# A change to a kernel

A Trainium2 kernel in Tile. Each change is traced through the code before it is run; then its result is given, and at the end why.

## The inputs

From the reference program:

~~~python
D_MODEL = 1024
BATCH = 1
SEQ = 256
DEPTH = 1
HEAD_DIM = 64
BLOCK = 128
DIL_PATTERNS = ((128, 1), (512, 4), (2048, 16))
N_DIL_GROUPS = 3
DIL_HEADS_PER_GROUP = 8
DIL_HEADS = N_DIL_GROUPS * DIL_HEADS_PER_GROUP
DIL_WIDTH = DIL_HEADS * HEAD_DIM
DIL_MERGED = DIL_HEADS_PER_GROUP * HEAD_DIM
SWA_WINDOW = 128
SWA_Q_HEADS = 16
SWA_KV_HEADS = 2
SWA_Q_WIDTH = SWA_Q_HEADS * HEAD_DIM
SWA_KV_WIDTH = SWA_KV_HEADS * HEAD_DIM
IN_WIDTHS = (DIL_WIDTH, DIL_WIDTH, DIL_WIDTH, SWA_Q_WIDTH, SWA_KV_WIDTH, SWA_KV_WIDTH, D_MODEL, D_MODEL)
IN_WIDTH = sum(IN_WIDTHS)
MOE_GROUPS = 4
EXPERTS_PER_GROUP = 8
N_EXPERTS = MOE_GROUPS * EXPERTS_PER_GROUP
TOP_K = 2
D_EXPERT = 512
RMS_EPS = 1e-6
kernel_name = 'hybrid_dilated_swa_sink_hiermoe_block'
_drawn_inputs = setup_inputs
def setup_inputs(seed: int = 0) -> dict:
    key = jax.random.key(seed)
    ks = jax.random.split(key, 20)
    f32 = jnp.float32
    def nrm(k, shape, fan_in):
        return jax.random.normal(k, shape, f32) * (fan_in ** -0.5)
    return {
        'x': jax.random.normal(ks[0], (BATCH, SEQ, D_MODEL), f32),
        'g_mix': 1.0 + 0.05 * jax.random.normal(ks[1], (DEPTH, D_MODEL), f32),
        'w_in': nrm(ks[2], (DEPTH, D_MODEL, IN_WIDTH), D_MODEL),
        'sinks': jax.random.normal(ks[3], (DEPTH, SWA_Q_HEADS), f32),
        'w_br_dil': nrm(ks[4], (DEPTH, DIL_MERGED, D_MODEL), DIL_MERGED),
        'w_br_swa': nrm(ks[5], (DEPTH, SWA_Q_WIDTH, D_MODEL), SWA_Q_WIDTH),
        'w_out': nrm(ks[6], (DEPTH, D_MODEL, D_MODEL), D_MODEL),
        'g_ffn': 1.0 + 0.05 * jax.random.normal(ks[7], (DEPTH, D_MODEL), f32),
        'w_group': nrm(ks[8], (DEPTH, D_MODEL, MOE_GROUPS), D_MODEL),
        'b_group': 0.01 * jax.random.normal(ks[9], (DEPTH, MOE_GROUPS), f32),
        'w_router': nrm(ks[10], (DEPTH, D_MODEL, N_EXPERTS), D_MODEL),
        'b_router': 0.01 * jax.random.normal(ks[11], (DEPTH, N_EXPERTS), f32),
        'w_e_gate': nrm(ks[12], (DEPTH, N_EXPERTS, D_MODEL, D_EXPERT), D_MODEL),
        'w_e_up': nrm(ks[13], (DEPTH, N_EXPERTS, D_MODEL, D_EXPERT), D_MODEL),
        'w_e_down': nrm(ks[14], (DEPTH, N_EXPERTS, D_EXPERT, D_MODEL), D_EXPERT),
        'g_final': 1.0 + 0.05 * jax.random.normal(ks[15], (D_MODEL,), f32),
    }
def setup_inputs(seed=0):
    import zlib
    import numpy as np
    out = dict(_drawn_inputs(seed))
    spreads = {}
    factors = {'b_group': 6.28, 'b_router': 3.94}
    for name, (base, spread) in spreads.items():
        noise = np.random.default_rng([zlib.crc32(name.encode()), seed]).standard_normal(out[name].shape)
        drawn = base * np.exp(spread * noise) if base else spread * noise
        out[name] = __import__('jax').numpy.asarray(drawn.astype(out[name].dtype))
    for name, factor in factors.items():
        out[name] = (out[name] * factor).astype(out[name].dtype)
    return out
~~~

## The kernel

This version passes the check below. Parts that the changes do not touch are left out, as marked.

~~~python
from contextlib import ExitStack
import numpy as np
import concourse.bass as bass
import concourse.tile as tile
from concourse import mybir
from concourse._compat import with_exitstack
F32 = mybir.dt.float32
F32R = mybir.dt.float32r
I32 = mybir.dt.int32
U32 = mybir.dt.uint32
AF = mybir.ActivationFunctionType
ALU = mybir.AluOpType
AX = mybir.AxisListType
P = 128
T = 256
D = 1024
NT = T // P
NK = D // P
EPS = 1e-6
NE = 32
NG = 4
HID = 512
CAP = 32
REP = P // CAP
DIL_UNITS = (1, 4, 16)
DIL_BACK = (128, 128, 128)
O_QD, O_KD, O_VD, O_QS, O_KS, O_VS, O_GD, O_GS = 0, 1536, 3072, 4608, 5632, 5760, 5888, 6912
BIG = 1e30
WARM = 6
def _constants():
    p = np.arange(P)[:, None]
    c = np.arange(2 * P)[None, :]
    d1 = p + P - c
    def dist(delta, unit, back, ratio):
        ok = (delta >= 0) & (delta % unit == 0) & (delta <= back * unit)
        return np.where(ok, delta * ratio, BIG)
    ratio = [2.0 ** (-8.0 * g / 3.0) for g in range(3)]
    cols = []
    for h in range(2):
        tok = 4 * (p % 64) + 2 * h + p // 64
        cols.append(dist(tok - (4 * (c % 64) + c // 64), DIL_UNITS[0], DIL_BACK[0], ratio[0]))
        for g in (1, 2):
            cols.append(dist(4 * (p % 64 - c[:, :64]), DIL_UNITS[g], DIL_BACK[g], ratio[g]))
    cols.append(dist(d1, 1, 127, 1.0))
    big = np.concatenate(cols, axis=1)
    ident = np.eye(P)
    tri = (p < np.arange(P)[None, :]).astype(np.float64)
    count = np.tile(np.arange(1, CAP + 1)[None, :], (P, 1))
    eidx = np.tile(np.arange(NE)[None, :], (P, 1))
    gwt = np.tile(BIG * np.array([4.0, 3.0, 2.0, 1.0])[None, :], (P, 1))
    half = np.arange(P) // 64
    qd = np.stack([-0.125 / _sig_dil(2 * a + half) for a in range(4)], axis=1)
    qs = np.stack([-0.125 / _sig_swa(2 * a + half) for a in range(8)], axis=1)
    small = np.concatenate([ident, tri, count, eidx, gwt, qd, qs], axis=1)
    return small.astype(np.float32), big.astype(np.float32)
def _sig_dil(i):
    return 2.0 ** (-(i + 1) / 3.0)
def _sig_swa(h):
    return 2.0 ** (-(h + 1) / 2.0)
C_ID, C_TRI, C_CNT, C_EIX, C_GWT, C_QD, C_QS = 0, 128, 256, 288, 320, 324, 328
C_SMALL = 336
C_DIL = 768
C_BIG = 1024
@with_exitstack
def tile_hybrid_block(
    ctx: ExitStack,
    tc: tile.TileContext,
    x, g_mix, w_in, w_kvs, sinks, w_br_dil, w_br_swa, w_out, g_ffn, w_group, b_group,
    w_router, b_router, w_e_gu, w_e_down, g_final, c_small, c_big, out,
):
    nc = tc.nc
    x, out = x[0], out[0]
    w_group, w_router = w_group[0], w_router[0]
    sb = ctx.enter_context(tc.tile_pool(name="sb", bufs=1))
    ps = ctx.enter_context(tc.tile_pool(name="ps", bufs=1, space=bass.MemoryType.PSUM))
    V, A, PE, SP = nc.vector, nc.scalar, nc.tensor, nc.sync
    def slot(i, shape, name, dt=F32):
        return sb.tile(shape, dt, tag=f"s{i}", name=name)
    quad = [ps.tile([P, 512], F32, tag=f"quad{g}", name=f"quad{g}") for g in range(4)]
    def bank(tag, shape, name):
        return ps.tile(shape, F32, tag=tag, name=name)
    def by_class(ap):
        return ap.rearrange("p (c j) -> p c j", c=4)
    def in_order(ap):
        return ap.rearrange("p (j c) -> p c j", c=4)
    ordered = [False]
    def mm(o, lhsT, rhs, start, stop):
        i = PE.matmul(o, lhsT, rhs, start=start, stop=stop, skip_group_check=True)
        if ordered[0]:
            tc.keep_in_program_order(i)
        return i
    def turn128(o, src):
        i = PE.transpose(o, src, ident)
        if ordered[0]:
            tc.keep_in_program_order(i)
    xt = slot(0, [P, NT, D], "xt")
    cs = sb.tile([P, C_SMALL], F32, tag="cs", name="cs")
    ident = cs[:, C_ID:C_ID + P]
    grow = sb.tile([8, P], F32, tag="ct1", name="grow")
    frow = sb.tile([8, P], F32, tag="ct0", name="frow")
    SP.dma_start(xt[:, 0, :], x[0:P])
    A.dma_start(ident, c_small[:, C_ID:C_ID + P])
    SP.dma_start(xt[:, 1, :], x[P:T])
    A.dma_start(grow, g_mix[0].rearrange("(k p) -> k p", p=P))
    warm = sb.tile([P, 2], F32, tag="warm", name="warm")
    nc.gpsimd.memset(warm[:, 0:1], 1.0)
    nc.gpsimd.memset(warm[:, 1:2], EPS)
    eps = warm[:, 1:2]
    wout = sb.tile([P, 1], F32, tag="wout", name="wout")
    A.activation(wout, warm[:, 0:1], AF.Sqrt)
    spin = slot(24, [P, T], "spin")
    V.memset(spin[:, 0:T], 0.0)
    spun = bank("V", [P, 512], "spun")
    for _ in range(WARM):
        mm(spun[:, 0:T], spin[:, 0:P], spin[:, 0:T], True, True)
    class Stream:
        def __init__(self, items):
            self.items, self.tiles, self.n, self.free = items, {}, 0, [16, 17, 18, 19]
        def load(self):
            if self.n >= len(self.items):
                return
            src, nk, ncol = self.items[self.n]
            s = self.free.pop(0)
            t = slot(s, [P, 4, 512], f"w{self.n}")
            step = 2 if self.n == 0 else nk
            for j in range(0, nk, step):
                SP.dma_start(t[:, j:j + step, :ncol], src[:, j:j + step, :])
            self.tiles[self.n] = (t, s)
            self.n += 1
    units = []
    items = []
    def unit(src, nk, ncol, kind, arg=None):
        first = len(items)
        for k0 in range(0, nk, 4):
            items.append((src[k0 // 4], 4, ncol))
        units.append(dict(first=first, nk=nk, ncol=ncol, kind=kind, arg=arg))
# ... lines 137 to 154 left out
    for _ in range(4):
        stream.load()
    SP.dma_start(cs[:, P:], c_small[:, P:])
    SP.dma_start(frow, g_ffn[0].rearrange("(k c) -> k c", c=P))
    cb = slot(9, [P, C_DIL], "cb")
    SP.dma_start(cb, c_big[:, 0:C_DIL])
    s24 = slot(24, [P, 2048], "pps")
    pps = s24[:, 0:1536].rearrange("p (i c) -> p i c", i=2)
    far = s24[:, 1536:1792]
    SP.dma_start(far, c_big[:, C_DIL:])
    sink = sb.tile([P, 16], F32, tag="sink", name="sink")
    SP.dma_start(sink, sinks[0:1, :].to_broadcast([P, 16]))
    wr = sb.tile([P, NK, NG + NE], F32, tag="ct1", name="wr")
    with nc.allow_non_contiguous_dma(reason="router weights: rows of 16 and 128 bytes, once"):
        for k2 in range(4):
            rows = slice(k2 * 256, (k2 + 1) * 256)
            SP.dma_start(wr[:, 2 * k2:2 * k2 + 2, 0:NG], w_group[rows, :].rearrange("(r p) c -> p r c", r=2))
            SP.dma_start(wr[:, 2 * k2:2 * k2 + 2, NG:], w_router[rows, :].rearrange("(r p) c -> p r c", r=2))
    rb = sb.tile([P, NG + NE], F32, tag="rb", name="rb")
    SP.dma_start(rb[:, 0:NG], b_group[0:1, :].to_broadcast([P, NG]))
    SP.dma_start(rb[:, NG:], b_router[0:1, :].to_broadcast([P, NE]))
    conv_next = [0, 0]
    wtiles = {}
    wslot = {}
    def convert(order=lambda i: i):
        u, kp = conv_next
        if u >= len(units):
            return
        un = units[u]
        n, half = un["first"] + kp // 2, kp % 2
        while stream.n <= n:
            stream.load()
        raw, s = stream.tiles[n]
        nk = 2
        ncol = un["ncol"]
# ... lines 190 to 192 left out
        r = raw[:, 2 * half:2 * half + nk, :ncol]
        order(A.copy(w[:, 0, :, :ncol], r))
        order(V.tensor_tensor(
            out=w[:, 1, :, :ncol], in0=r, in1=w[:, 0, :, :ncol].bitcast(F32), op=ALU.subtract))
# ... lines 197 to 213 left out
    def sm(name, shape, dt=F32):
        return sb.tile(shape, dt, tag=name, name=name)
    def rstd_of(dst, ssq):
        A.activation(dst, ssq, AF.Sqrt, scale=1.0 / D, bias=eps)
        V.reciprocal(dst, dst)
# ... lines 219 to 221 left out
    diag = sb.tile([P, 1024], F32, tag="PT", name="diag")
    hT_hi = slot(2, [P, NK, T], "hT_hi", F32R)
    hT_lo = slot(3, [P, NK, T], "hT_lo", F32R)
    pin = tc.keep_in_program_order
# ... lines 226 to 229 left out
        pin(V.tensor_tensor_reduce(out=ht[:, t, 512:D], in0=xt[:, t, 512:D], in1=xt[:, t, 512:D], scale=1.0,
                                   scalar=0.0, op0=ALU.mult, op1=ALU.add, accum_out=ssq[:, t, 1:2]))
# ... lines 232 to 235 left out
        pin(V.tensor_tensor(out=ssq[:, t, 0:1], in0=ssq[:, t, 0:1], in1=ssq[:, t, 1:2], op=ALU.add))
# ... lines 237 to 239 left out
    def turn(k):
        for t in range(NT):
            mm(hps[k][:, t * P:(t + 1) * P], xt[:, t, k * P:(k + 1) * P], diag[:, t * P:(t + 1) * P], True, True)
# ... lines 243 to 264 left out
    vst = sb.tile([P, 2, P], F32, tag="yl", name="vs")
# ... lines 266 to 268 left out
    late, gates, mixed = {}, [], {}
    bankn = [0]
    def acc():
        bankn[0] ^= 1
        return bank(f"A{bankn[0]}", [P, 512], f"acc{acc.n}")
    acc.n = 0
    def three(o, a_hi, a_lo, b_hi, b_lo, start, stop):
        mm(o, a_hi, b_hi, start, False)
        mm(o, a_lo, b_hi, False, False)
        mm(o, a_hi, b_lo, False, stop)
    freed = []
    flip = [0]
    def copy_any(dst, src):
        flip[0] ^= 1
        if flip[0]:
            V.tensor_copy(dst, src)
        else:
            A.copy(dst, src)
    def evac(un, half, o):
# ... lines 288 to 291 left out
        elif kind == "kvs":
            vT = sb.tile([P, T], F32, tag="ct0", name="vT")
# ... lines 294 to 349 left out
        elif kind == "brs":
            if half == 0:
                mixed[arg] = (sb.tile([P, 2, 4, T], F32R, tag="PT", name="mixed0") if arg == 0
# ... lines 353 to 410 left out
    def softmax(pt_, parts, sinkcols=None):
        n = len(parts)
        nm = sb.tile([P, 4], F32, tag=f"nm{softmax.n % 2}", name=f"nm{softmax.n}")
        den = sb.tile([P, 4], F32, tag=f"den{softmax.n % 2}", name=f"den{softmax.n}")
# ... lines 415 to 417 left out
        for i, (s, dist, scale, init) in enumerate(parts):
# ... lines 419 to 425 left out
        if sinkcols is not None:
            es = sb.tile([P, 4], F32, tag="es", name=f"es{softmax.n}")
# ... lines 428 to 436 left out
    nsink = sm("nsink", [P, 16])
    V.tensor_scalar(nsink, sink, -1.0, None, op0=ALU.mult)
    turnedp = sb.tile([P, 2, 768], F32, tag="PT", name="pT")
    more = slot(20, [P, 2048], "pT2")[:, 0:1536].rearrange("p (i c) -> p i c", i=2)
    turned4 = [turnedp[:, 0, :], turnedp[:, 1, :], more[:, 0, :], more[:, 1, :]]
    def swa_pair(a):
        kv = a // 4
        sc = quad[2 * (a % 2):2 * (a % 2) + 2]
        for b in range(2):
            for t in range(NT):
                n = P * (t + 1)
                q, o = qs[b][:, a, t * P:(t + 1) * P], sc[b][:, T * t:T * t + n]
                mm(o, q, kx[:, kv, 0:n], True, False)
                mm(o, q, kxl[:, kv, 0:n], False, True)
        pp = pps[:, a % 2, :]
        parts = []
        for b in range(2):
            h = 2 * a + b
            parts.append((sc[b][:, 0:P], far[:, P:T], _sig_swa(h), nsink[:, h:h + 1]))
            parts.append((sc[b][:, T:2 * T], far, _sig_swa(h), nsink[:, h:h + 1]))
        softmax(pp, parts, sink[:, 2 * a:2 * a + 2])
        yield
        pT = turnedp[:, a % 2, :]
        for b in range(2):
            tp = bank("T", [P, 512], f"stp{a}_{b}")
            for j in range(3):
                PE.transpose(tp[:, j * P:(j + 1) * P], pp[:, 384 * b + j * P:384 * b + (j + 1) * P], ident)
            copy_any(pT[:, 384 * b:384 * b + 384], tp[:, 0:384])
            yield
        o = bank("V", [P, 512], f"spv{a}")
        for b in range(2):
            r = slice(64 * b, 64 * b + 64)
            mm(o[r, 0:T], vs[0][:, 64 * kv:64 * kv + 64], pT[:, 384 * b:384 * b + T], True, False)
        for b in range(2):
            r = slice(64 * b, 64 * b + 64)
            mm(o[r, P:T], vs[1][:, 64 * kv:64 * kv + 64], pT[:, 384 * b + T:384 * b + 384], False, True)
        ys_hi, ys_lo = late["ys_hi"], late["ys_lo"]
        hi, lo, on = by_class(ys_hi[:, a, :]), by_class(ys_lo[:, a, :]), in_order(o[:, 0:T])
        A.copy(hi, on)
        V.tensor_tensor(out=lo, in0=on, in1=hi.bitcast(F32), op=ALU.subtract)
        yield
    def dil_slot(i):
        a, b = i // 2, i % 2
        r = slice(64 * b, 64 * b + 64)
        sc = quad[2 * (i % 2):2 * (i % 2) + 2]
        for h in range(2):
            q = qa[:, b, a, h * P:(h + 1) * P]
            mm(sc[h][:, 0:T], q, ka[:, b, a, :], True, False)
            mm(sc[h][:, 0:T], q, kal[:, b, a, :], False, True)
        for h in range(2):
            for g in (1, 2):
                for cc in range(2):
                    cl = slice(P * h + 64 * cc, P * h + 64 * cc + 64)
                    mm(sc[h][64 * cc:64 * cc + 64, 192 + 64 * g:256 + 64 * g], qk[g][r, 0, a, cl], qk[g][r, 1, a, cl],
                       True, True)
        pp = pps[:, i % 2, :]
        softmax(pp, [(sc[h][:, 0:384], cb[:, 384 * h:384 * h + 384], _sig_dil(i), BIG) for h in range(2)])
        yield
        pT = turned4[i % 4]
        for j in range(3):
            tp = bank("T", [P, 512], f"dtp{i}_{j}")
            for h in range(2):
                PE.transpose(tp[:, h * P:(h + 1) * P], pp[:, 384 * h + j * P:384 * h + (j + 1) * P], ident)
            copy_any(pT[:, T * j:T * j + T], tp[:, 0:T])
            yield
        if b == 0:
            return
        o = bank("V", [P, 512], f"dpv{a}")
        two = [(slice(64 * j, 64 * j + 64), slice(64 * (2 * a + j), 64 * (2 * a + j) + 64), turned4[(2 * a + j) % 4])
               for j in range(2)]
        for t in range(NT):
            for r, hc, pT in two:
                mm(o[r, 0:T], vd[t][:, 0, hc], pT[:, T * t:T * t + T], t == 0, False)
        for c in range(4):
            cl = slice(64 * c, 64 * c + 64)
            for r, hc, pT in two:
                mm(o[r, cl], vd[c // 2][:, 1 + c % 2, hc], pT[:, 2 * T + 64 * c:2 * T + 64 * c + 64], False, c == 3)
        A.copy(yd[:, 0, a, :], o[:, 0:T])
        V.tensor_tensor(out=yd[:, 1, a, :], in0=o[:, 0:T], in1=yd[:, 0, a, :].bitcast(F32), op=ALU.subtract)
        yield
    def pipelined(gens, parts):
        gens = list(gens)
        n = len(gens)
        for i in range(n + 2):
            if i < n:
                next(gens[i])
                yield
            mid = gens[i - 1] if 0 < i <= n else None
            if mid:
                next(mid)
                yield
            if i >= 2:
                for _ in gens[i - 2]:
                    yield
            if mid:
                for _ in range(parts - 1):
                    next(mid)
                    yield
    def interleave(main, side, ratio):
        credit = 0.0
        live = True
        for _ in main:
            credit += ratio
            while live and credit >= 1.0:
                credit -= 1.0
                live = next(side, "end") != "end"
        while live:
            live = next(side, "end") != "end"
    def steps_of(kinds):
        for u, un in enumerate(units):
            if un["kind"] in kinds:
                yield from unit_steps(u)
    chunk_items = []
    for e in range(NE):
        for k2 in range(4):
            chunk_items.append((e, 0, k2))
        for h in range(2):
            chunk_items.append((e, 1, h))
    ring = []
    chunks = {}
    nchunk = [0]
    def fill(t, e, what, i):
        if what == 0:
            SP.dma_start(t, w_e_gu[e, i].rearrange("p u r c -> p (u r c)"))
        else:
            parts = 2 if (e, i) == (NE - 1, 1) else 1
            n = 2 // parts
            for j in range(parts):
                SP.dma_start(
                    t[:, 1024 * n * j:1024 * n * (j + 1)],
                    w_e_down[e, i, :, n * j:n * (j + 1), :].rearrange("p c o -> p (c o)"))
    def next_slot(name):
        nchunk[0] += 1
        return slot(ring[(nchunk[0] - 1) % len(ring)], [P, 2048], name)
    def release(*slots):
        for s in slots:
            ring.append(s)
            prefetch(1)
    def prefetch(n):
        for _ in range(n):
            m = nchunk[0]
            if m >= len(chunk_items):
                return
            e, what, i = chunk_items[m]
            t = next_slot(f"ew{m}")
            fill(t, e, what, i)
            chunks[(e, what, i)] = t
    rs2 = sm("rs2", [P, 2])
    ss2 = sm("ss2", [P, 2, 4])
    gate = sm("gate", [P, NT, NE])
    asg = sm("asg", [P, NT, NE])
    pos = sm("pos", [P, NT, NE])
    rt = {}
    spare = [0]
    def room(n):
        spare[0] += n
        return late["ws"][:, 1536 + spare[0] - n:1536 + spare[0]]
    def route_piece(t, k):
        x2 = late["x2"]
        tp = bank("TV"[k % 2], [P, 512], f"xtp{t}_{k}")
        junk = sb.tile([P, T], F32, tag="yl", name=f"junk{t}_{k}")
        A.activation(junk, late["x"][:, t, T * k:T * k + T], AF.Square, accum_out=ss2[:, t, k:k + 1])
        for r in range(2):
            turn128(tp[:, r * P:(r + 1) * P], x2[:, t, 2 * k + r, :])
        if t == 0:
            xT = sb.tile([P, T], F32, tag=("ct0", "yh")[k % 2], name=f"x2T{t}_{k}")
        else:
            xT = late["ws"][:, 512 + T * k:512 + T * k + T]
        V.tensor_copy(xT, tp[:, 0:T])
        rt["x2T", t, k] = xT
    def route_logits(t, k):
        xT = rt["x2T", t, k]
        for r in range(2):
            rt["last"] = mm(quad[t][:, 0:NG + NE], xT[:, r * P:(r + 1) * P], wr[:, 2 * k + r, :],
                            k + r == 0, k + r == 4)
    def route_rstd(t):
        V.tensor_reduce(ss2[:, t, 0:1], ss2[:, t, :], axis=AX.X, op=ALU.add)
        rstd_of(rs2[:, t:t + 1], ss2[:, t, 0:1])
    def route_pick(t):
        lg = room(NG + NE)
        V.scalar_tensor_tensor(out=lg, in0=quad[t][:, 0:NG + NE], scalar=rs2[:, t:t + 1], in1=rb,
                               op0=ALU.mult, op1=ALU.add)
        gm = room(8)
        oh = room(8)
        V.tensor_reduce(gm[:, 0:1], lg[:, 0:NG], axis=AX.X, op=ALU.max)
        V.scalar_tensor_tensor(out=oh[:, 0:4], in0=lg[:, 0:NG], scalar=gm[:, 0:1], in1=cs[:, C_GWT:C_GWT + 4],
                               op0=ALU.is_ge, op1=ALU.mult)
        V.tensor_reduce(gm[:, 1:2], oh[:, 0:4], axis=AX.X, op=ALU.max)
        me = room(NE)
        V.scalar_tensor_tensor(
            out=me.rearrange("p (g e) -> p g e", g=NG), in0=oh[:, 0:4].unsqueeze(2).to_broadcast([P, NG, 8]),
            scalar=gm[:, 1:2], in1=lg[:, NG:].rearrange("p (g e) -> p g e", g=NG), op0=ALU.subtract, op1=ALU.add)
        t8 = room(8)
        i8 = sm(f"i8{t}", [P, 8], U32)
# ... lines 631 to 635 left out
        eix = cs[:, C_EIX:C_EIX + NE]
        V.tensor_scalar(a1, eix, f8[:, 0:1], None, op0=ALU.is_equal)
        V.scalar_tensor_tensor(out=asg[:, t, :], in0=eix, scalar=f8[:, 1:2], in1=a1, op0=ALU.is_equal, op1=ALU.add)
        rt["pick", t] = (lg, gm, oh, t8, a1)
    def route_place(t):
        pp_ = bank(f"A{t}", [P, 512], f"pos{t}")
        if t == 0:
            mm(pp_[:, 0:NE], cs[:, C_TRI:C_TRI + P], asg[:, 0, :], True, True)
        else:
            mm(pp_[:, 0:NE], warm[:, 0:1].to_broadcast([P, P]), asg[:, 0, :], True, False)
            mm(pp_[:, 0:NE], cs[:, C_TRI:C_TRI + P], asg[:, 1, :], False, True)
        V.scalar_tensor_tensor(out=pos[:, t, :], in0=pp_[:, 0:NE], scalar=1.0, in1=asg[:, t, :], op0=ALU.add, op1=ALU.mult)
    def route_gates(t):
        lg, gm, oh, t8, a1 = rt["pick", t]
        wv = room(8)
        V.tensor_scalar(gm[:, 2:3], gm[:, 0:1], -1.0, None, op0=ALU.mult)
        tc.keep_in_program_order(
            A.activation(oh[:, 0:4], lg[:, 0:NG], AF.Exp, bias=gm[:, 2:3], accum_out=wv[:, 0:1]))
        V.tensor_tensor(out=wv[:, 1:2], in0=t8[:, 1:2], in1=t8[:, 0:1], op=ALU.subtract)
        tc.keep_in_program_order(A.activation(wv[:, 2:3], wv[:, 1:2], AF.Exp))
        V.scalar_tensor_tensor(out=wv[:, 3:4], in0=wv[:, 2:3], scalar=1.0, in1=wv[:, 0:1], op0=ALU.add, op1=ALU.mult)
        V.reciprocal(wv[:, 4:5], wv[:, 3:4])
        V.tensor_tensor(out=wv[:, 5:6], in0=wv[:, 4:5], in1=wv[:, 2:3], op=ALU.mult)
        a2 = room(NE)
        V.tensor_tensor(out=a2, in0=asg[:, t, :], in1=a1, op=ALU.subtract)
        V.tensor_scalar(a1, a1, wv[:, 4:5], None, op0=ALU.mult)
        V.scalar_tensor_tensor(out=gate[:, t, :], in0=a2, scalar=wv[:, 5:6], in1=a1, op0=ALU.mult, op1=ALU.add)
    for _ in steps_of(("qd", "kd", "vd")):
        pass
# ... lines 665 to 667 left out
    for g in gates:
        A.activation(g[:, 0], g[:, 0], AF.Sigmoid)
    late["ys_hi"] = slot(4, [P, 8, T], "ys_hi", F32R)
    late["ys_lo"] = slot(5, [P, 8, T], "ys_lo", F32R)
    V.tensor_tensor(out=wr, in0=wr, in1=fcol.unsqueeze(2).to_broadcast([P, NK, NG + NE]), op=ALU.mult)
    interleave(steps_of(("gs", "brd")), pipelined((swa_pair(a) for a in range(8)), 2), 32.0 / 23.0)
    release(2, 3, 10, 1, 24, 11, 21)
    for g in gates:
        A.activation(g[:, 1], g[:, 1], AF.Sigmoid)
    A.activation(wout, warm[:, 0:1], AF.Sqrt)
    for _ in steps_of(("brs",)):
        pass
    release(4, 5, 25)
    late["x2"] = x2 = late["x"].rearrange("p t (k c) -> p t k c", k=NK)
    outs = steps_of(("out",))
    at = {
# ... lines 684 to 687 left out
    for i, _ in enumerate(outs):
# ... lines 689 to 705 left out
    def count():
        cp = bank("V", [P, 512], "cnt")
        for t in range(NT):
            mm(cp[:, 0:NE], warm[:, 0:1].to_broadcast([P, P]), asg[:, t, :], t == 0, t == NT - 1)
        cmax = sm("cmax", [P, 1])
        over = sm("over", [P, 1])
        V.tensor_reduce(cmax, cp[:, 0:NE], axis=AX.X, op=ALU.max)
        V.tensor_scalar(over, cmax, float(CAP), None, op0=ALU.is_gt)
        V.tensor_copy(overi, over[0:1, :])
        V.scalar_tensor_tensor(out=gov, in0=pos, scalar=float(CAP), in1=gate, op0=ALU.is_gt, op1=ALU.mult)
    ws = [late["ws"][:, 768 * i:768 * i + 768] for i in range(2)]
    xes = sb.tile([P, 2, D], F32, tag="PT", name="xes")
    yacc = [q.rearrange("p (t c) -> p t c", t=NT) for q in quad]
    xeT = {}
    started = [False]
    def gather(e0):
        q = e0 // REP % 2
        dp = ws[q][:, 0:256].rearrange("p (t s) -> p t s", t=NT)
        xe = xes[:, q, :]
        xeT[e0 // REP] = xe
        def pick(t):
            eq = V.tensor_tensor(
                out=dp[:, t, :].rearrange("p (e s) -> p e s", e=REP),
                in0=cs[:, C_CNT:C_CNT + CAP].unsqueeze(1).to_broadcast([P, REP, CAP]),
                in1=pos[:, t, e0:e0 + REP].unsqueeze(2).to_broadcast([P, REP, CAP]), op=ALU.is_equal)
            if e0 <= 2 * REP:
                tc.keep_in_program_order(eq)
            V.tensor_scalar(dp[:, t, :], dp[:, t, :], rs2[:, t:t + 1], None, op0=ALU.mult)
        def products(g, hh, t):
            for j in range(4):
                kr = 4 * hh + j
                mm(g[:, j * P:(j + 1) * P], x2[:, t, kr, :], dp[:, t, :], t == 0 and j == 0, t == NT - 1)
        def normed(g, hh):
            for j in range(4):
                col = fcol[:, 4 * hh + j:4 * hh + j + 1]
                dst, src = xe[:, hh * 512 + j * P:hh * 512 + (j + 1) * P], g[:, j * P:(j + 1) * P]
                if j % 2:
                    A.activation(dst, src, AF.Copy, scale=col)
                else:
                    V.tensor_scalar(dst, src, col, None, op0=ALU.mult)
        if e0 == 0:
            for j in range(REP):
                nc.gpsimd.tensor_scalar(
                    dp[:, 0, CAP * j:CAP * j + CAP], cs[:, C_CNT:C_CNT + CAP], pos[:, 0, j:j + 1],
                    rs2[:, 0:1], op0=ALU.is_equal, op1=ALU.mult)
            gs = [bank("TV"[hh], [P, 512], f"ga0_{hh}") for hh in range(2)]
            for hh in range(2):
                products(gs[hh], hh, 0)
            yield
            pick(1)
            for hh in range(2):
                products(gs[hh], hh, 1)
                normed(gs[hh], hh)
            return
        for t in range(NT):
            pick(t)
        for hh in range(2):
            g = bank("T", [P, 512], f"ga{e0}_{hh}")
            for t in range(NT):
                products(g, hh, t)
            normed(g, hh)
            yield
    def scatter_matrix(e):
        dd = ws[e % 2][:, 256:512].rearrange("p (t s) -> p t s", t=NT)
        for t in range(NT):
            eq = V.tensor_scalar(dd[:, t, :].rearrange("p (g s) -> p g s", g=REP),
                                 cs[:, C_CNT:C_CNT + CAP].unsqueeze(1).to_broadcast([P, REP, CAP]),
                                 pos[:, t, e:e + 1], None, op0=ALU.is_equal)
            if e < 2:
                tc.keep_in_program_order(eq)
        cp_ = bank("T", [P, 512], f"ct{e}")
        for t in range(NT):
            PE.transpose(cp_[:, t * P:(t + 1) * P], dd[:, t, :], ident)
        for t in range(NT):
            mm(cp_[:, T:T + 1], dd[:, t, :], gate[:, t, e:e + 1], t == 0, t == NT - 1)
        ct = sb.tile([P, T], F32R, tag=f"ct{e % 2}", name=f"cts{e}")
        gsl = sb.tile([P, 1], F32, tag=f"gsl{e % 2}", name=f"gsl{e}")
        V.tensor_copy(ct, cp_[:, 0:T])
        V.tensor_copy(gsl, cp_[:, T:T + 1])
        return ct, gsl
    def gateup(e):
        gu = bank(f"A{e % 2}", [P, 512], f"gu{e}")
        xe = xeT[e // REP]
        s0 = (e % REP) * CAP
        for k2 in range(4):
            w = chunks[(e, 0, k2)].rearrange("p (u r c) -> p u r c", u=2, r=2)
            for r in range(2):
                kr = 2 * k2 + r
                for j in range(REP):
                    mm(gu[CAP * j:CAP * j + CAP, 0:256], xe[:, kr * P + s0:kr * P + s0 + CAP],
                       w[:, :, r, P * j:P * j + P], kr == 0, kr == 7)
            if k2 == 3:
                ac = ws[e % 2][:, 512:640]
                A.activation(ac, gu[:, 0:P], AF.Silu)
                if e == NE - 1:
                    tc.keep_in_program_order(A.activation(wout, warm[:, 0:1], AF.Sqrt))
                V.tensor_tensor(out=ac, in0=ac, in1=gu[:, P:2 * P], op=ALU.mult)
                acts[e] = ac
            yield
    acts = {}
    y_last = []
    def finish(e):
        ac = acts.pop(e)
        tp = bank("T", [P, 512], f"atp{e}")
        turn128(tp[:, 0:P], ac)
        aT = ws[e % 2][:, 640:768]
        V.tensor_copy(aT, tp[:, 0:P])
        if e == NE - 1:
            busy(e, 2)
        yield
        dn = bank("V", [P, 512], f"dn{e}")
        for c in range(4):
            w = chunks[(e, 1, c // 2)].rearrange("p (c o) -> p c o", c=2)
            for g in range(REP):
                mm(dn[CAP * g:CAP * g + CAP, 0:256], aT[:, CAP * c:CAP * c + CAP],
                   w[:, c % 2, 256 * g:256 * g + 256], c == 0, c == 3)
        ct, gsl = cts.pop(e)
        y_hi = sb.tile([P, 256], F32R, tag="yh", name=f"y_hi{e}")
        y_lo = sb.tile([P, 256], F32R, tag="yl", name=f"y_lo{e}")
        A.activation(y_hi, dn[:, 0:256], AF.Copy, scale=gsl)
        y_last[:] = [y_hi]
        V.scalar_tensor_tensor(out=y_lo, in0=dn[:, 0:256], scalar=gsl, in1=y_hi.bitcast(F32),
                               op0=ALU.mult, op1=ALU.subtract)
        yield
        order = [(t, i, g) for t in range(NT) for i in range(2) for g in range(REP)]
        if e == NE - 1:
            order.sort(key=lambda a: (a[2], a[1]))
        for t, i, g in order:
            r = slice(CAP * g, CAP * g + CAP)
            mm(yacc[g][:, t, :], ct[r, t * P:(t + 1) * P], (y_hi, y_lo)[i][r, :],
               e == 0 and t == 0 and i == 0, e == NE - 1 and i == 1)
        yield
    cts = {}
    fs = sm("fs", [P, NT, REP])
    fr = sm("fr", [P, NT])
    def norm(gf, zq, zo):
        for t in range(NT):
            for g in range(REP):
                A.activation(zq, yacc[g][:, t, :], AF.Square, accum_out=fs[:, t, g:g + 1])
                V.tensor_tensor(out=zo[:, t, g, :], in0=yacc[g][:, t, :], in1=gf[:, g, :], op=ALU.mult)
            V.tensor_reduce(fr[:, t:t + 1], fs[:, t, :], axis=AX.X, op=ALU.add)
            rstd_of(fr[:, t:t + 1], fr[:, t:t + 1])
            for h in range(2):
                z = zo[:, t, 2 * h:2 * h + 2, :]
                if h == 1:
                    A.activation(z, z, AF.Copy, scale=fr[:, t:t + 1])
                else:
                    V.tensor_scalar(z, z, fr[:, t:t + 1], None, op0=ALU.mult)
                SP.dma_start(out[t * P:(t + 1) * P, 512 * h:512 * h + 512], z.rearrange("p g c -> p (g c)"))
    def general(*tiles):
        rv = nc.values_load(overi[0:1, 0:1], min_val=0, max_val=1)
        tl = [chunks[k] for k in sorted(chunks) if k[0] == NE - 1]
        with tc.If(rv > 0):
            h2T, wg, wd0, wd1, misc = tl[0], tl[1], tl[2], tl[3], tl[4]
            dg = misc[:, 0:256]
            aT = misc[:, 256:1280].rearrange("p (j t) -> p j t", j=4)
            ysc = misc[:, 1280:1792]
            gc = misc[:, 1792:1794]
            sgl = misc[:, 1794:2048]
            for t in range(NT):
                V.tensor_scalar(dg[:, t * P:(t + 1) * P], ident, rs2[:, t:t + 1], None, op0=ALU.mult)
            for kr in range(8):
                o = bank("T", [P, 512], f"ov{kr}")
                for t in range(NT):
                    mm(o[:, t * P:(t + 1) * P], x2[:, t, kr, :], dg[:, t * P:(t + 1) * P], True, True)
                V.tensor_scalar(h2T[:, kr * T:(kr + 1) * T], o[:, 0:T], fcol[:, kr:kr + 1], None, op0=ALU.mult)
            wgv = wg.rearrange("p (u k r c) -> p u k r c", u=2, k=4, r=2)
            with tc.For_i(0, NE, 1) as e:
                for t in range(NT):
                    V.tensor_copy(gc[:, t:t + 1], gov[:, t, bass.ds(e, 1)])
                for i, wd in enumerate((wd0, wd1)):
                    SP.dma_start(
                        wd.rearrange("p (c o) -> p c o", c=2),
                        w_e_down[bass.ds(e, 1), i].rearrange("a p c o -> p (a c) o"))
                for j in range(4):
                    for u in range(2):
                        for k2 in range(4):
                            SP.dma_start(
                                wgv[:, u, k2],
                                w_e_gu[bass.ds(e, 1), k2, :, u, :, j * P:(j + 1) * P].rearrange(
                                    "a p r c -> p (a r) c"))
                    o = bank("T", [P, 512], f"og{j}")
                    for u in range(2):
                        for kr in range(8):
                            mm(o[:, u * T:(u + 1) * T], wgv[:, u, kr // 2, kr % 2, :], h2T[:, kr * T:(kr + 1) * T],
                               kr == 0, kr == 7)
                    A.activation(aT[:, j, :], o[:, 0:T], AF.Silu)
                    V.tensor_tensor(out=aT[:, j, :], in0=aT[:, j, :], in1=o[:, T:2 * T], op=ALU.mult)
                for t in range(NT):
                    for g in range(2):
                        o = bank("V", [P, 512], f"od{t}{g}")
                        for c in range(4):
                            wd = (wd0, wd1)[c // 2].rearrange("p (c o) -> p c o", c=2)
                            mm(o, aT[:, c, t * P:(t + 1) * P], wd[:, c % 2, 512 * g:512 * g + 512], c == 0, c == 3)
                        V.tensor_scalar(ysc, o, gc[:, t:t + 1], None, op0=ALU.mult)
                        for q in range(2):
                            mm(yacc[2 * g + q][:, t, :], ident, ysc[:, 256 * q:256 * q + 256], False, False)
            A.activation(wout, gc[:, 0:1], AF.Sqrt)
            norm(*tiles)
    def busy(e, n):
        idle = bank(f"A{1 - e % 2}", [P, 512], f"idle{busy.n}")
        busy.n += 1
        for _ in range(n):
            mm(idle[:, 0:T], y_last[0][:, 0:P], y_last[0], True, True)
    busy.n = 0
    def run(g, n=1):
        for _ in range(n):
            next(g, None)
    gat = gather(0)
    next(gat)
    route_place(1)
    next(gat, None)
    ordered[0] = False
    for t in range(NT):
        route_gates(t)
    count()
    fin = gat = iter(())
    for e in range(NE):
        if e % REP == 0 and e + REP < NE:
            gat = gather(e + REP)
        gu = gateup(e)
        run(gu)
        run(fin)
        if e == NE // 2:
            for t in range(NT):
                for g in range(REP):
                    mm(yacc[g][:, t, :], ident, late["x"][:, t, 256 * g:256 * g + 256], False, False)
        for _ in range(3):
            ordered[0] = e >= NE - 2
            if ordered[0]:
                busy(e, 3)
            run(gu)
        if e == NE - 1:
            busy(e, 2)
        prefetch(4)
        fin = finish(e)
        cts[e] = scatter_matrix(e)
        run(fin)
        run(gat)
        run(fin)
        prefetch(2)
        if e == NE - 2:
            gf = next_slot("gf")
            SP.dma_start(gf[:, 0:D], g_final.rearrange("(a d) -> a d", a=1).to_broadcast([P, D]))
    run(fin)
    ordered[0] = False
    zq = next_slot("zq")[:, 0:256]
    zo = next_slot("zo").rearrange("p (t g c) -> p t g c", t=NT, g=REP)
    tiles = (gf[:, 0:D].rearrange("p (g c) -> p g c", g=REP), zq, zo)
    norm(*tiles)
    general(*tiles)
_INS = ["x", "g_mix", "w_in", "w_kvs", "sinks", "w_br_dil", "w_br_swa", "w_out", "g_ffn", "w_group", "b_group",
        "w_router", "b_router", "w_e_gu", "w_e_down", "g_final"]
def _blocks(w):
    k, c = w.shape
    return w.reshape(k // 512, 4, P, c // 512, 512).transpose(3, 0, 2, 1, 4)
def _laid_out(inputs):
    a = {name: np.asarray(v) for name, v in inputs.items()}
    n, d = a["x"].shape[1:]
    a["x"] = a["x"].reshape(n // 4, 4, d).transpose(1, 0, 2).reshape(1, n, d)
    w = a["w_in"][0]
    a["w_in"] = _blocks(np.concatenate([w[:, :O_KS], w[:, O_GD:]], axis=1))
    a["w_kvs"] = w[:, O_KS:O_GD].reshape(1, 2, 4, P, 256).transpose(0, 1, 3, 2, 4)
    for name in ("w_br_dil", "w_br_swa", "w_out"):
        a[name] = _blocks(a[name][0])
    gu = np.stack([a["w_e_gate"][0], a["w_e_up"][0]], axis=1)
    a["w_e_gu"] = gu.reshape(NE, 2, 4, 2, P, HID).transpose(0, 2, 4, 1, 3, 5)
    a["w_e_down"] = a["w_e_down"][0].reshape(NE, 2, 2, P, D).transpose(0, 1, 3, 2, 4)
    return a
def kernel(**inputs):
    import concourse.bacc as bacc
    from concourse.bass_utils import run_bass_kernel_spmd
    nc = bacc.Bacc("TRN2", target_bir_lowering=False, num_devices=1, dynamic_dma_scratch_size=512)
    arrays, args = {}, []
    def given(name, a):
        a = np.ascontiguousarray(a)
        arrays[name] = a
        args.append(nc.dram_tensor(name, a.shape, mybir.dt.from_np(a.dtype), kind="ExternalInput").ap())
    n, d = inputs["x"].shape[1:]
    laid_out = _laid_out(inputs)
    for name in _INS:
        given(f"in_{name}_dram", laid_out[name])
    small, big = _constants()
    given("c_small_dram", small)
    given("c_big_dram", big)
    args.append(nc.dram_tensor("out_0_dram", inputs["x"].shape, F32, kind="ExternalOutput").ap())
    with tile.TileContext(nc) as tc:
        tile_hybrid_block(tc, *args)
    r = run_bass_kernel_spmd(nc, [arrays], core_ids=[0])
    return np.ascontiguousarray(
        r.results[0]["out_0_dram"].reshape(4, n // 4, d).transpose(1, 0, 2)).reshape(1, n, d)
~~~

## The check

Each version is built for the chip and then run in the instruction-level simulator with its race detector on. The run must end, and the outputs must be finite and agree with the reference within bounds. A version can fail by a data race, a semaphore race, a deadlock, NaN or inf, wrong values, a read of memory that it has not written, or a refusal by the build. The simulator fills memory that was never written with NaN and refuses most reads of bytes that still belong to an earlier tile. Tile gives a tile its slot at its first write; tiles of one tag take their slots in the order in which the code first writes them, while other ready work may be reordered; a deadlock over slots is found when the kernel is built. The race detector takes semaphore waits and drains, with what follows from them, as order. Queue order serves between TensorE's matmuls and transposes, except in the row-tile case below; on another engine it does not order a compute instruction's write after an earlier compute instruction's read, whatever the distance. It also counts as data races, when nothing orders them, two engines on one PSUM bank and 32-partition quadrant, reads included; two matmuls from different row tiles of one tiling mode into one bank and quadrant; and two Pool instructions in which different Q7 cores both read or both write the same 16 partitions, the cores being counted from each operand's start partition. A wait on an engine's compute instruction covers its earlier compute instructions. Most reads of SBUF or PSUM bytes last written under another tensor's name are refused, padding included.

## Change 1, to the kernel above

~~~diff
--- before.py
+++ after.py
@@ -66,7 +66,7 @@
     ctx: ExitStack,
     tc: tile.TileContext,
     x, g_mix, w_in, w_kvs, sinks, w_br_dil, w_br_swa, w_out, g_ffn, w_group, b_group,
-    w_router, b_router, w_e_gu, w_e_down, g_final, c_small, c_big, out,
+    w_router, b_router, w_e_gu, w_e_down, w_e_last, g_final, c_small, c_big, out,
 ):
     nc = tc.nc
     x, out = x[0], out[0]
@@ -559,12 +559,11 @@
         if what == 0:
             SP.dma_start(t, w_e_gu[e, i].rearrange("p u r c -> p (u r c)"))
         else:
-            parts = 2 if (e, i) == (NE - 1, 1) else 1
-            n = 2 // parts
-            for j in range(parts):
-                SP.dma_start(
-                    t[:, 1024 * n * j:1024 * n * (j + 1)],
-                    w_e_down[e, i, :, n * j:n * (j + 1), :].rearrange("p c o -> p (c o)"))
+            if e == NE - 1:
+                for j in range(2):
+                    SP.dma_start(t[:, 1024 * j:1024 * j + 1024], w_e_last[2 * i + j].rearrange("p c o -> p (c o)"))
+            else:
+                SP.dma_start(t, w_e_down[e, i].rearrange("p c o -> p (c o)"))
     def next_slot(name):
         nchunk[0] += 1
         return slot(ring[(nchunk[0] - 1) % len(ring)], [P, 2048], name)
@@ -835,6 +834,29 @@
             mm(yacc[g][:, t, :], ct[r, t * P:(t + 1) * P], (y_hi, y_lo)[i][r, :],
                e == 0 and t == 0 and i == 0, e == NE - 1 and i == 1)
         yield
+    def finish_last(e):
+        ac = acts.pop(e)
+        tp = bank("T", [P, 512], f"atp{e}")
+        turn128(tp[:, 0:P], ac)
+        aT = ws[e % 2][:, 640:768]
+        V.tensor_copy(aT, tp[:, 0:P])
+        busy(e, 2)
+        yield
+        ct, gsl = cts.pop(e)
+        for g in range(REP):
+            dn = bank(("V", f"A{1 - e % 2}", "T", f"A{e % 2}")[g], [P, 512], f"dn{e}_{g}")
+            w = chunks[(e, 1, g // 2)][:, 1024 * (g % 2):1024 * (g % 2) + 1024].rearrange("p (c o) -> p c o", c=4)
+            for c in range(4):
+                for j in range(REP):
+                    mm(dn[CAP * j:CAP * j + CAP, 0:64], aT[:, CAP * c:CAP * c + CAP],
+                       w[:, c, 64 * j:64 * j + 64], c == 0, c == 3)
+            y = sb.tile([P, 64], F32, tag=("yh", "yl")[g % 2], name=f"y{e}_{g}")
+            pin(V.tensor_scalar(y, dn[:, 0:64], gsl, None, op0=ALU.mult))
+            for t in range(NT):
+                for j in range(REP):
+                    r = slice(CAP * j, CAP * j + CAP)
+                    mm(yacc[g][:, t, 64 * j:64 * j + 64], ct[r, t * P:(t + 1) * P].bitcast(F32), y[r, :], False, True)
+            norm_quarter(g)
     cts = {}
     fs = sm("fs", [P, NT, REP])
     fr = sm("fr", [P, NT])
@@ -852,6 +874,32 @@
                 else:
                     V.tensor_scalar(z, z, fr[:, t:t + 1], None, op0=ALU.mult)
                 SP.dma_start(out[t * P:(t + 1) * P, 512 * h:512 * h + 512], z.rearrange("p g c -> p (g c)"))
+    end = {}
+    def norm_quarter(g):
+        gf, zq, zo = end["tiles"]
+        for t in range(NT):
+            pin(A.activation(zq, yacc[g][:, t, :], AF.Square, accum_out=fs[:, t, g:g + 1]))
+            pin(V.tensor_tensor(out=zo[:, t, g, :], in0=yacc[g][:, t, :], in1=gf[:, g, :], op=ALU.mult))
+        if g < REP - 1:
+            return
+        pin(V.tensor_reduce(fr, fs, axis=AX.X, op=ALU.add))
+        pin(A.activation(fr, fr, AF.Sqrt, scale=1.0 / D, bias=eps))
+        pin(V.reciprocal(fr, fr))
+        for t, k in ((0, 2), (1, 1)):
+            z = zo[:, t, 0:k, :]
+            pin(A.activation(z, z, AF.Copy, scale=fr[:, t:t + 1]))
+            SP.dma_start(out[t * P:(t + 1) * P, 0:256 * k], z.rearrange("p g c -> p (g c)"))
+            z = zo[:, t, k:, :]
+            pin(V.tensor_scalar(z, z, fr[:, t:t + 1], None, op0=ALU.mult))
+            SP.dma_start(out[t * P:(t + 1) * P, 256 * k:D], z.rearrange("p g c -> p (g c)"))
+    def gains():
+        gf, zq, zo = end["tiles"]
+        for h in range(2):
+            o = bank("TV"[h], [P, 512], f"gains{h}")
+            for k in range(4):
+                mm(o[:, k * P:(k + 1) * P], ident[0:8, 4 * h + k:4 * h + k + 1].to_broadcast([8, P]), grows, True, True)
+            A.copy(gf[:, 2 * h:2 * h + 2, :], o.rearrange("p (g c) -> p g c", g=2))
+    grows = late["ws"][0:8, 1536:1536 + P]
     def general(*tiles):
         rv = nc.values_load(overi[0:1, 0:1], min_val=0, max_val=1)
         tl = [chunks[k] for k in sorted(chunks) if k[0] == NE - 1]
@@ -938,24 +986,25 @@
         if e == NE - 1:
             busy(e, 2)
         prefetch(4)
-        fin = finish(e)
+        if e == NE - 1:
+            gains()
+        fin = (finish_last if e == NE - 1 else finish)(e)
         cts[e] = scatter_matrix(e)
         run(fin)
         run(gat)
         run(fin)
         prefetch(2)
+        if e == 2:
+            A.dma_start(grows, g_final.rearrange("(k p) -> k p", p=P))
         if e == NE - 2:
             gf = next_slot("gf")
-            SP.dma_start(gf[:, 0:D], g_final.rearrange("(a d) -> a d", a=1).to_broadcast([P, D]))
+            zo = next_slot("zo").rearrange("p (t g c) -> p t g c", t=NT, g=REP)
+            end["tiles"] = (gf[:, 0:D].rearrange("p (g c) -> p g c", g=REP), gf[:, D:D + 256], zo)
     run(fin)
     ordered[0] = False
-    zq = next_slot("zq")[:, 0:256]
-    zo = next_slot("zo").rearrange("p (t g c) -> p t g c", t=NT, g=REP)
-    tiles = (gf[:, 0:D].rearrange("p (g c) -> p g c", g=REP), zq, zo)
-    norm(*tiles)
-    general(*tiles)
+    general(*end["tiles"])
 _INS = ["x", "g_mix", "w_in", "w_kvs", "sinks", "w_br_dil", "w_br_swa", "w_out", "g_ffn", "w_group", "b_group",
-        "w_router", "b_router", "w_e_gu", "w_e_down", "g_final"]
+        "w_router", "b_router", "w_e_gu", "w_e_down", "w_e_last", "g_final"]
 def _blocks(w):
     k, c = w.shape
     return w.reshape(k // 512, 4, P, c // 512, 512).transpose(3, 0, 2, 1, 4)
@@ -970,6 +1019,7 @@
         a[name] = _blocks(a[name][0])
     gu = np.stack([a["w_e_gate"][0], a["w_e_up"][0]], axis=1)
     a["w_e_gu"] = gu.reshape(NE, 2, 4, 2, P, HID).transpose(0, 2, 4, 1, 3, 5)
+    a["w_e_last"] = a["w_e_down"][0, NE - 1].reshape(4, P, 4, 256).transpose(2, 1, 0, 3)
     a["w_e_down"] = a["w_e_down"][0].reshape(NE, 2, 2, P, D).transpose(0, 1, 3, 2, 4)
     return a
 def kernel(**inputs):
~~~

### Trace

1. Hunks in order.
- Signature, `_INS`: new input `w_e_last` before `g_final` in both.
- `fill`: expert 31's down chunks come from `w_e_last[2*i+j]`, two DMAs of 1024 columns each.
- `finish_last`: PSUM tags T, V, A0, A1; F32 `y` tiles [P,64] in tags yh, yl; matmuls into `yacc[g]`; calls `norm_quarter(g)`.
- `norm_quarter`: `zq`, `fs`, `zo`, `fr`, `out`.
- `gains`: banks T and V, reads `grows`, writes `gf`. `grows` is `ws[0:8, 1536:1664]`.
- Main loop: `gains()` at e=31, the `grows` DMA at e=2, slots `gf` and `zo` taken at e=30, `zq` becomes `gf[:, 1024:1280]`.
- Host: `w_e_last` layout.

2. Layout. `w_e_down[0,31]` is [512,1024]; `reshape(4,P,4,256)` gives (c,p,g,o), and the transpose gives (g,p,c,o). Chunk `g//2`, columns `1024*(g%2)`, holds `w_e_last[g]`: g=0 is chunk 0 low half, g=3 is chunk 1 high half. `w[:, c, 64j:64j+64]` is hidden block c, output columns 256g+64j onward. `aT[:, 32c:32c+32]` is hidden block c over 32 slots. So `dn[32j+s, o]` is slot s, column 256g+64j+o, and the scatter writes `yacc[g][:, t, 64j+o]`. The indices agree. `gsl` and `ct` are replicated over the four 32-row groups by `scatter_matrix`, so row group j carries the right gate and selector.

3. Accumulation in `dn`. Each j writes its own quadrant, with `c == 0` as start. The Trainium skill, PSUM — Partial Sum Buffer, states that a first matmul clears bits only on the quadrants it writes, so the four groups are independent. All four read 128 rows, so they are column tiles of one row tile.

4. Scatter into `yacc[g]`. In `finish` the line is `mm(yacc[g][:, t, :], ct[r, ...], (y_hi, y_lo)[i][r, :], ...)` with `r = slice(CAP*g, CAP*g+CAP)`: row tile g writes `quad{g}` only, so each row tile has its own bank. The new line is `mm(yacc[g][:, t, 64*j:64*j+64], ct[r, t*P:(t+1)*P].bitcast(F32), y[r, :], False, True)` with `r = slice(CAP*j, CAP*j+CAP)`.
- g=0, t=0: j=0 reads partitions 0-31 and writes `quad0` columns 0-63. j=1 reads 32-63 and writes columns 64-127. j=2 reads 64-95 and writes 128-191. j=3 reads 96-127 and writes 192-255.
- g=0, t=1: columns 256-511 of the same bank, row tiles 0 to 3 again.
- g=3, t=1, j=3: partitions 96-127, `quad3` columns 448-511.

Every output spans 128 partitions, hence all four quadrants. All eight matmuls of one g have K=32, M=128, one tiling mode.

5. Does anything order j=0 against j=1? Their columns are disjoint, so no data dependency joins them. All wait on the same `V.tensor_scalar` that writes `y`, and nothing lies between them. `ordered[0]` is true at e=31, so `mm` calls `tc.keep_in_program_order`, which by its name fixes queue order; no printed line adds a semaphore wait or a drain. The check accepts queue order between TensorE's matmuls and transposes, except between two matmuls from different row tiles of one tiling mode into one bank and quadrant. The same PSUM page of the Trainium skill states that different row tiles cannot access one bank at the same time, that software must synchronise them, and that such writes raised the collision error at four or more fp32 columns; these have 64. Finding: row tiles 0 and 1 write `quad0` in the same quadrants unordered, first at e=31, g=0, t=0, j=1, on every schedule.

6. Accumulation bits in `yacc`. The only start is at e=0, and every column was written since, so `start=False` adds. The values would be right apart from step 5.

7. PSUM slots at e=31. Tag T runs `gains0`, `ct31`, `atp31`, `dn31_2`; V runs `dn30`, `gains1`, `dn31_0`; A0 runs the `idle` tiles, then `dn31_1`; A1 runs `gu31`, then `dn31_3`. `gu31` is released by the Silu and the multiply, and `atp31` by the copy to `aT`, all earlier in the code. Each predecessor's readers precede the successor's first write, so no cycle forms.

8. Tags yh and yl. `busy(e, 2)` in `finish_last` reads `y_last[0]`, which is `y_hi30` in yh, before the yield. `y31_0` takes yh after it. `y31_2` waits for the g=0 scatter matmuls, which precede the pinned g=2 matmuls on TensorE. On VectorE the pinned order is y0, two `zo` products, y1, and so on, each needing only earlier work.

9. Generator count. At e=31 the first `run(fin)` reaches the yield, and the second runs the whole g loop with `cts[31]` already set. The trailing `run(fin)` finds the generator exhausted. The third part of `finish(30)` runs at the top of e=31, ahead of these.

10. `grows` against `room`. The first `room` calls hand out columns from 1536: `lg` 36, `gm` 8, `oh` 8, `me` 32, `t8` 8 and more, which covers 1536-1663. These are read last in `route_gates`, before the loop. The DMA at e=2 writes the same tile `ws`, so the dependency is tracked and the name matches. `gate`, `pos` and `asg` are separate tiles. Part of `route_pick` is left out, as is the allocation of `gov`; an in-order `room` call there would fall after the picks. Is the DMA legal? It is fp32 to fp32 from the ACT queue, 8 rows of 512 bytes, all written before `gains` reads them.

11. `gains`. `ident[0:8, m:m+1]` broadcast to [8,128] selects row m=4h+k of `grows`, so `o[p, 128k+n] = g_final[128m+n]`. h=0 fills `gf` columns 0-511, and h=1 fills 512-1023. All reads start at partition 0, one row tile. Each start clears bits only; nothing accumulates, and all 512 columns are written before `A.copy`.

12. Ring slots. By the end of e=30 all chunks are loaded if the lookahead is at least 6. `gf` takes the same index as before, and `zo` takes the one `zq` had. `zo` is first written at g=0 of e=31. If its slot held one of expert 31's down chunks it would deadlock, but those are the last two indices (190, 191) while `zo` is 193, and the printed `release` calls alone give ten slots. It displaces an earlier chunk, whose readers are done.

13. `norm_quarter`. `zq` shares the tile `gf`, at columns that `gains` never writes, and is only written. ScalarE and VectorE both read `yacc[g]`, one tile, which Tile serialises by bank. `fs` [P,2,4] is complete after g=3, and the reduce gives `fr` [P,2]. For t=0 the stores cover columns 0-511 and 512-1023; for t=1 they cover 0-255 and 256-1023, so all of `out` is written. `general` keeps `norm` and the six chunks of expert 31, each still [P,2048].

14. Operands. `ct.bitcast(F32)` with F32 `y` gives matching dtypes at the same start partitions 0, 32, 64, 96. Whether the builder objects to a float32r tile read as fp32, the Trainium skill does not say; a refusal would come earlier but nothing printed points to it.

15. Weighing. Layout, slots and the norm close. The conflict of steps 4 and 5 is certain and ranks above the merely possible build refusal. The forecast is a data race: matmuls from different row tiles into one `yacc[g]` bank in `finish_last`.

Verdict before the run: it fails with a data race (chance of passing: 7 in 100).

### Result

The version failed with a data race.

~~~text
PsumBankConflict: PSUM bank conflict (core 0): PE WRITE(quad0_61) and the earlier PE WRITE(quad0_61) both use PSUM bank 0, partitions 0-31, and nothing orders them: the earlier instruction is PE instruction #4486 and engine PE is only synchronized with PE instructions through #4485. PSUM collision: two Tensor Engine matmuls from different row tiles (stationary operands at SBUF partitions 0 and 32, tiling mode 32x128) write the same PSUM bank quadrant (partitions 0-127 and 0-127) without ordering. The PE array runs different row tiles of one tiling mode concurrently; on trn2 this is NRT error 1004 (PSUM_COLLISION) at 4 or more fp32 columns per matmul and silently wrong sums at 1-2 columns.
Prior Instruction I-6685 :  PE Matmult wait:S[DVE_49]>=687 out=[dt.float32@quad0_61_set:[[512, 128], [1, 64]]] in=[dt.float32@y31_0_6683_set:[[64, 32], [1, 64]], dt.float32@cts31_6656_set:[[256, 32], [1, 128]]] start_tensor_calc=False stop_tensor_calc=True tile_size=(32, 128) tile_position=(0, 0) 
Current Instruction I-6686 :  PE Matmult out=[dt.float32@quad0_61_set+64:[[512, 128], [1, 64]]] in=[dt.float32@y31_0_6683_set+2048:[[64, 32], [1, 64]], dt.float32@cts31_6656_set+8192:[[256, 32], [1, 128]]] start_tensor_calc=False stop_tensor_calc=True tile_size=(32, 128) tile_position=(32, 0) 
~~~

## Trying a fix

Steps 4 and 5 found it: I-6685 (row tile 0, PE #4486) and I-6686 (row tile 32) write `quad0`, with PE synchronized only through #4485. The repair gives quarter `g` one row tile, `g`, as in `finish`; `dn` and `y` therefore hold 256 columns in that quadrant.

~~~diff
--- before.py
+++ after.py
@@ -847,14 +847,11 @@
             dn = bank(("V", f"A{1 - e % 2}", "T", f"A{e % 2}")[g], [P, 512], f"dn{e}_{g}")
             w = chunks[(e, 1, g // 2)][:, 1024 * (g % 2):1024 * (g % 2) + 1024].rearrange("p (c o) -> p c o", c=4)
+            r = slice(CAP * g, CAP * g + CAP)
             for c in range(4):
-                for j in range(REP):
-                    mm(dn[CAP * j:CAP * j + CAP, 0:64], aT[:, CAP * c:CAP * c + CAP],
-                       w[:, c, 64 * j:64 * j + 64], c == 0, c == 3)
-            y = sb.tile([P, 64], F32, tag=("yh", "yl")[g % 2], name=f"y{e}_{g}")
-            pin(V.tensor_scalar(y, dn[:, 0:64], gsl, None, op0=ALU.mult))
+                mm(dn[r, 0:256], aT[:, CAP * c:CAP * c + CAP], w[:, c, :], c == 0, c == 3)
+            y = sb.tile([P, 256], F32, tag=("yh", "yl")[g % 2], name=f"y{e}_{g}")
+            pin(V.tensor_scalar(y[r, :], dn[r, 0:256], gsl[r, :], None, op0=ALU.mult))
             for t in range(NT):
-                for j in range(REP):
-                    r = slice(CAP * j, CAP * j + CAP)
-                    mm(yacc[g][:, t, 64 * j:64 * j + 64], ct[r, t * P:(t + 1) * P].bitcast(F32), y[r, :], False, True)
+                mm(yacc[g][:, t, :], ct[r, t * P:(t + 1) * P].bitcast(F32), y[r, :], False, True)
             norm_quarter(g)
     cts = {}
~~~

Each `quad{g}` now receives only row tile `g`, as it did through expert 30, so the reported pair cannot recur. `dn`, `gsl`, `y` and `ct` meet on the same 32 partitions, and no unwritten row is read. The wider `y` is as large as the earlier tiles of its tags. The remaining risk is a second fault in `norm_quarter`, the final stores or `general`, which the run had not yet reached; nothing printed points to one. Chance of passing: 85 in 100.

The patched version passed the check.

The run confirms the cause in the simulator; the patched version was not run on a chip. It is a cure: no two row tiles share a bank in `finish_last`. It gives up spreading each quarter's down product over four quadrants and its scatter over four row tiles. The forecast's "only row tile `g`" overlooks the full-row `mm(yacc[g][:, t, :], ident, late["x"]...)` at expert 16 and the full-row matmul of `ysc` in `general`.

## Why change 1 failed

The deciding rule comes from the check and from the skill's PSUM page cited in step 5: matmuls from different row tiles of one tiling mode may not write one bank and quadrant at the same time, and queue order does not separate them. Before the change `finish` kept each row tile to its own `yacc[g]`. On a chip the run would be expected to end with an error: the skill page reports error 1004 from four fp32 columns upward, and these write 64 (not run on a chip).

The trace in hindsight. The forecast was right. Steps 4 and 5 decided it and hold, naming the exact pair with nothing between the two matmuls. The result bears on step 14: the build accepted the bitcast of `ct`, which the patched version keeps. The build found no slot deadlock, as steps 7, 8 and 12 expected. Step 10 rested partly on left-out lines of `route_pick` and on a guess about `gov`; step 12 left the lookahead of 6 as a condition, which the ten slots of the printed `release` calls meet, since each slot also calls `prefetch(1)`; whether left-out lines release more slots is not shown. The patched version keeps `grows`, `gains` and `norm_quarter` unchanged and passes the simulator check, so no second fault showed there.

To carry over. When a change slices the matmul operands by partition (`ct[r]`, `y[r]`), list the PSUM bank and quadrants that each row tile writes. Different row tiles of one tiling mode that write one bank and quadrant can collide even at disjoint columns, and program order alone does not separate them. Remedies include a bank for each row tile, one row tile for all of a bank's writes, as in the patch, or a semaphore wait between the writes.
